# A change to a kernel

A Trainium2 kernel in Tile for eight cores. Each change is traced through the code before it is run; then its result is given, and at the end why.

## The inputs

From the reference program:

~~~python
D_MODEL = 1024
BATCH = 1
SEQ = 512
DEPTH = 1
DEC_BATCH = 1
DEC_SEQ = 512
PAST_LEN = 128
GRID_W = 64
N_MIXERS = 3
EPS = 1e-6
NA_HEADS = 16
NA_HEAD_DIM = D_MODEL // NA_HEADS
NA_MAX_KH = 8
NA_KW = 16
POOL_WINDOWS = (2, 4, 8, 16)
POOL_GROUPS = 4
POOL_GROUP_DIM = D_MODEL // POOL_GROUPS
GLA_HEADS = 4
GLA_DK = D_MODEL // 2
GLA_DV = D_MODEL
GLA_HEAD_K = GLA_DK // GLA_HEADS
GLA_HEAD_V = GLA_DV // GLA_HEADS
GLA_GATE_RANK = 16
GLA_GATE_TAU = 16.0
GLA_CHUNK = 64
GLA_IN_WIDTH = 2 * GLA_DK + 2 * GLA_DV + 2 * GLA_GATE_RANK
N_EXPERTS = 16
EC_CAPACITY = 2
D_EXPERT = 2048
kernel_name = 'hybrid_bidir_encoder_na_pool_gla_ec'
_drawn_inputs = setup_float32
def setup_float32(seed: int = 0) -> dict:
    key = jax.random.key(0)
    ks = jax.random.split(key, 24)
    n_a, n_b, n_c = _mixer_counts()
    nrm = jax.random.normal
    f32 = jnp.float32
    return {
        'x_prompt': nrm(ks[0], (BATCH, SEQ, D_MODEL), f32),
        'x_sample': nrm(ks[1], (DEC_BATCH, DEC_SEQ, D_MODEL), f32),
        'norm_mix_g': 1.0 + 0.02 * nrm(ks[2], (DEPTH, D_MODEL), f32),
        'norm_ffn_g': 1.0 + 0.02 * nrm(ks[3], (DEPTH, D_MODEL), f32),
        'final_norm_g': 1.0 + 0.02 * nrm(ks[4], (D_MODEL,), f32),
        'na_w_qkv': nrm(ks[5], (n_a, D_MODEL, 3 * D_MODEL), f32) * D_MODEL ** -0.5,
        'na_rpb': 0.02 * nrm(ks[6], (n_a, NA_HEADS, 2 * NA_MAX_KH - 1, 2 * NA_KW - 1), f32),
        'na_w_o': nrm(ks[7], (n_a, D_MODEL, D_MODEL), f32) * D_MODEL ** -0.5,
        'pool_w': nrm(ks[8], (n_b, POOL_GROUPS, POOL_GROUP_DIM, POOL_GROUP_DIM), f32) * POOL_GROUP_DIM ** -0.5,
        'pool_scale': 1.0 + 0.02 * nrm(ks[9], (n_b, D_MODEL), f32),
        'gla_w_in': nrm(ks[10], (n_c, D_MODEL, GLA_IN_WIDTH), f32) * D_MODEL ** -0.5,
        'gla_w_gate_f': nrm(ks[11], (n_c, GLA_GATE_RANK, GLA_DK), f32) * GLA_GATE_RANK ** -0.5,
        'gla_b_gate_f': 0.1 * nrm(ks[12], (n_c, GLA_DK), f32),
        'gla_w_gate_b': nrm(ks[13], (n_c, GLA_GATE_RANK, GLA_DK), f32) * GLA_GATE_RANK ** -0.5,
        'gla_b_gate_b': 0.1 * nrm(ks[14], (n_c, GLA_DK), f32),
        'gla_norm_g': 1.0 + 0.02 * nrm(ks[15], (n_c, GLA_DV), f32),
        'gla_w_o': nrm(ks[16], (n_c, GLA_DV, D_MODEL), f32) * GLA_DV ** -0.5,
        'router_w': nrm(ks[17], (DEPTH, D_MODEL, N_EXPERTS), f32) * D_MODEL ** -0.5,
        'moe_w_gate': nrm(ks[18], (DEPTH, N_EXPERTS, D_MODEL, D_EXPERT), f32) * D_MODEL ** -0.5,
        'moe_w_up': nrm(ks[19], (DEPTH, N_EXPERTS, D_MODEL, D_EXPERT), f32) * D_MODEL ** -0.5,
        'moe_w_down': nrm(ks[20], (DEPTH, N_EXPERTS, D_EXPERT, D_MODEL), f32) * D_EXPERT ** -0.5,
    }
def setup_float32(seed=0):
    import zlib
    import numpy as np
    out = dict(_drawn_inputs(seed))
    spreads = {}
    factors = {'norm_mix_g': 5.91, 'norm_ffn_g': 3.479, 'final_norm_g': 2.87, 'na_rpb': 7.863}
    for name, (base, spread) in spreads.items():
        noise = np.random.default_rng([zlib.crc32(name.encode()), seed]).standard_normal(out[name].shape)
        drawn = base * np.exp(spread * noise) if base else spread * noise
        out[name] = __import__('jax').numpy.asarray(drawn.astype(out[name].dtype))
    for name, factor in factors.items():
        out[name] = (out[name] * factor).astype(out[name].dtype)
    return out
def setup_inputs():
    return {k: jnp.asarray(v).astype(jnp.bfloat16) for k, v in setup_float32(0).items()}
~~~

## The kernel

This version passes the check below.

~~~python
import numpy as np
import ml_dtypes
from concourse import mybir
import concourse.bass as bass
from contextlib import ExitStack
A8 = ("core_a", "core_b", "hbm")
AF = mybir.ActivationFunctionType
ALU = mybir.AluOpType
AX = mybir.AxisListType
BF = mybir.dt.bfloat16
F16 = mybir.dt.float16
F32 = mybir.dt.float32
I32 = mybir.dt.int32
NEG = -1.0e30
MAGIC = 0x5F3759DF
def input_shard_spec():
    return {
        "na_rpb": (None, A8, None, None),
        "moe_w_gate": (None, A8, None, None),
        "moe_w_up": (None, A8, None, None),
        "moe_w_down": (None, A8, None, None),
    }
def _const_tables():
    p = np.arange(128)
    ident = np.eye(128, dtype=np.float32)
    same = (p[:, None] // 64 == p[None, :] // 64).astype(np.float32)
    fold = (p[:, None] % 64 == p[None, :] % 64).astype(np.float32)
    sel_e = [fold * (p[:, None] // 64 == e) for e in range(2)]
    pick = fold[:, 0:64]
    low = (511 - (np.arange(8)[None, :] * 64 + p[:, None] % 64)).astype(np.int32)
    masks = np.zeros((3, 128, 4, 8, 8), np.float32)
    for v, b in enumerate((0, 1, 3)):
        for row in range(128):
            col = 16 * b + 8 * (row // 64) + row % 8
            start = min(max(col - 8, 0), 48)
            key = 16 * b - 8 + np.arange(32)
            ok = (key >= start) & (key < start + 16)
            masks[v, row] = np.where(ok, 0.0, NEG).reshape(4, 1, 8)
    masks = masks.reshape(3, 128, 256).transpose(1, 0, 2).reshape(128, 768)
    sel = np.zeros((128, 8, 128), np.float32)
    for q in range(128):
        half, rq, c8 = q // 64, (q // 8) % 8, q % 8
        sel[15 - 8 * half - c8, 7 - rq, q] = 1.0
    sel = sel.reshape(128, 1024)
    iota = np.repeat((np.arange(128, dtype=np.float32) % 64)[None], 128, axis=0)
    f32 = np.concatenate([ident, same, sel_e[0], sel_e[1], fold, low.view(np.float32)], axis=1).astype(np.float32)
    b16 = np.concatenate([ident, iota, masks, sel], axis=1).astype(ml_dtypes.bfloat16)
    return f32, b16
SYNC = mybir.DependencyInfo(mybir.DependencyClass.Sync, mybir.DependencyReason.DATA)
DEPTH = 2
N_E = 12
ENG = mybir.EngineType
def kernel(tc, ins, outs):
    nc = tc.nc
    t_f32, t_b16 = _const_tables()
    c_f32 = nc.inline_tensor(t_f32, name="c_f32")
    c_b16 = nc.inline_tensor(t_b16, name="c_b16")
    rpb_pad = nc.dram_tensor("rpb_pad", [1, 1024], BF)
    groups = [list(range(8))]
    with ExitStack() as es:
        fix = es.enter_context(tc.sbuf_pool(name="fix", bufs=1))
        u_in = [fix.tile([128, 8, 512], BF, name=f"u_in{s}") for s in range(2)]
        y_in = [fix.tile([128, 8, 512], BF, name=f"y_in{s}") for s in range(2)]
        E = [fix.tile([128, 4096], BF, name=f"E{i}") for i in range(N_E)]
        at_in = [fix.tile([128, 8, 64], F16, name=f"at_in{s}") for s in range(2)]
        aff_in = [fix.tile([128, 8], F32, name=f"aff_in{s}") for s in range(2)]
        fin = [E[6 + s][:].rearrange("p (r f) -> p r f", r=8) for s in range(2)]
        coll = es.enter_context(
            tc.collective(
                replica_groups=groups,
                shared_outs=[t[:] for t in u_in + y_in + at_in + aff_in] + fin,
                sems=10,
            )
        )
        sems = list(coll.sems)
        wo = fix.tile([128, 8, 1024], BF, name="wo")
        AT = fix.tile([128, 8192], BF, name="AT")
        def carve(t, start, n_bytes, dt):
            v = t[:, start // 2:(start + n_bytes) // 2]
            return v if dt == BF else v.bitcast(dt)
        cf = fix.tile([128, 648], F32, name="cf")
        cb = fix.tile([128, 1024], BF, name="cb")
        id32, same, fold = cf[:, 0:128], cf[:, 128:256], cf[:, 512:640]
        sel_e = [cf[:, 256:384], cf[:, 384:512]]
        pick, low = cf[:, 512:576], cf[:, 640:648].bitcast(I32)
        idb, iota, masks = cb[:, 0:128], cb[:, 128:256], cb[:, 256:1024]
        id16 = fix.tile([128, 128], F16, name="id16")
        ones32 = fix.tile([128, 128], F32, name="ones32")
        gm = fix.tile([128, 8], BF, name="gm")
        gf_c = fix.tile([128, 8], BF, name="gf_c")
        wr = fix.tile([128, 8, 16], BF, name="wr")
        wr32 = fix.tile([128, 8, 16], F32, name="wr32")
        gfb = fix.tile([128, 512], BF, name="gfb")
        g3b = fix.tile([128, 512], BF, name="g3b")
        xown = [fix.tile([128, 512], BF, name=f"xown{s}") for s in range(2)]
        gmf = fix.tile([128, 8], F32, name="gmf")
        zer = fix.tile([1, 128], BF, name="zer")
        h = [fix.tile([128, 512], F32, name=f"h{s}") for s in range(2)]
        scr = fix.tile([128, 512], F32, name="scr")
        u = fix.tile([128, 512], BF, name="u")
        Pm = [fix.tile([128, 8, 64], BF, name=f"Pm{e}") for e in range(2)]
        dg16 = fix.tile([128, 8, 64], F16, name="dg16")
        xs = [[fix.tile([128, 8, 64], BF, name=f"xs{s}{e}") for e in range(2)] for s in range(2)]
        Cm = [fix.tile([128, 2, 8, 64], F16, name=f"Cm{s}") for s in range(2)]
        hidB = [fix.tile([128, 16, 64], BF, name=f"hidB{s}") for s in range(2)]
        oo = [[fix.tile([128, 512], BF, name=f"oo{s}{e}") for e in range(2)] for s in range(2)]
        jd = [hidB[0][:, 8 * i:8 * i + 8].rearrange("p a b -> p (a b)") for i in range(2)]
        ja = [fix.tile([128, 512], BF, name=f"ja{i}") for i in range(2)]
        keys = hidB[1][:].rearrange("p a b -> p (a b)").bitcast(F32)
        ao = fix.tile([128, 8, 64], F16, name="ao")
        mid2 = es.enter_context(tc.sbuf_pool(name="mid2", bufs=2))
        psum = es.enter_context(tc.psum_pool(name="psum", bufs=1))
        def ps(tag, shape, dt=F32):
            return psum.tile(shape, dt, name=tag, bufs={"q": 2, "s": 3}.get(tag, 1))
        xsb = [E[10 + s][:].rearrange("p (m d) -> p m d", m=4) for s in range(2)]
        xT = [t[:].rearrange("p a b -> p (a b)").rearrange("p (k t) -> p k t", k=8) for t in u_in]
        wraw = E[9][:, 0:3072].rearrange("p (k i f) -> p k i f", k=8, i=3)
        y0, y1 = [t[:].rearrange("p a b -> p (a b)") for t in y_in]
        whi = y0[:, 0:2048].rearrange("p (k f) -> p k f", k=8)
        wlo = y0[:, 2048:4096].rearrange("p (k f) -> p k f", k=8)
        wv = y1[:, 0:1024].bitcast(F16).rearrange("p (k f) -> p k f", k=8)
        rb = y1[:, 1024:2048].bitcast(F32)
        dg = [y1[:, 2048 + 1024 * s:3072 + 1024 * s].bitcast(F32) for s in range(2)]
        qs = carve(AT, 0, 2304, F32)
        ks = carve(AT, 2304, 2560, F32)
        vs = carve(AT, 4864, 1024, F16).rearrange("p (m f) -> p m f", m=4)
        pr = [carve(AT, 5888 + 1024 * i, 1024, F16).rearrange("p (a b) -> p a b", a=2) for i in range(2)]
        pn = [carve(AT, 7936 + 1024 * i, 1024, F16).rearrange("p (a b) -> p a b", a=2) for i in range(2)]
        pT = [carve(AT, 9984 + 1024 * i, 1024, F16).rearrange("p (a b) -> p a b", a=4) for i in range(2)]
        bias = carve(AT, 12032, 3072, BF).rearrange("p (h v f) -> p h v f", h=2, v=3)
        sel = AT[0:16, 7936 // 2:7936 // 2 + 1024].rearrange("p (a b) -> p a b", a=8)
        hk = AT[0:16, 9984 // 2:9984 // 2 + 960].rearrange("p (a b c) -> p a b c", a=2, b=15)
        junk = carve(AT, 5888, 2048, BF)
        stream = []
        def chain_dma(out, in_):
            d = nc.sync.dma_start(out=out, in_=in_)
            if len(stream) >= DEPTH:
                tc.add_manual_dep(d.ins, stream[-DEPTH].ins.name, SYNC, reason="keep the DMA queue short")
            stream.append(d)
        x_dram = [ins["x_prompt"][0], ins["x_sample"][0]]
        def load_x(s, *eng):
            xv = x_dram[s].rearrange("(r c) d -> r c d", r=8)
            for m in range(4):
                for hf in range(2):
                    c0 = (16 * m - 8 + 8 * hf) % 64
                    eng[hf].dma_start(out=xsb[s][hf * 64:hf * 64 + 64, m], in_=xv[:, c0:c0 + 8])
        def rsqrt_mean(ss, out, n, tag):
            ms = mid2.tile([128, n], F32, name=tag + "ms")
            nc.vector.tensor_scalar(ms[:], ss, 1.0 / 1024.0, 1e-6, op0=ALU.mult, op1=ALU.add)
            t = mid2.tile([128, n], I32, name=tag + "t")
            nc.vector.tensor_scalar(t[:], ms[:].bitcast(I32), 1, None, op0=ALU.logical_shift_right)
            y = mid2.tile([128, n], F32, name=tag + "y")
            nc.vector.tensor_scalar(y[:].bitcast(I32), t[:], -1.0, float(MAGIC), op0=ALU.mult, op1=ALU.add)
            hx = mid2.tile([128, n], F32, name=tag + "hx")
            nc.vector.tensor_scalar(hx[:], ms[:], -0.5, None, op0=ALU.mult)
            a = mid2.tile([128, n], F32, name=tag + "a")
            for it in range(2):
                dst = out if it == 1 else y[:]
                if n == 1:
                    nc.vector.scalar_tensor_tensor(a[:], y[:], y[:], hx[:], op0=ALU.mult, op1=ALU.mult)
                else:
                    nc.vector.tensor_tensor(a[:], y[:], y[:], op=ALU.mult)
                    nc.vector.tensor_tensor(a[:], a[:], hx[:], op=ALU.mult)
                nc.vector.scalar_tensor_tensor(dst, a[:], 1.5, y[:], op0=ALU.add, op1=ALU.mult)
        def transposes(s):
            for k in range(8):
                pt = ps("qsqss"[k % 5] if s == 0 else "q", [128, 512], BF)
                for m in range(4):
                    nc.tensor.transpose(pt[:, m * 128:(m + 1) * 128], xsb[s][:, m, k * 128:(k + 1) * 128], idb)
                if k % 2:
                    nc.scalar.copy(xT[s][:, k], pt[:])
                else:
                    nc.vector.tensor_copy(xT[s][:, k], pt[:])
                yield 0.4
        def weight_prep():
            nc.vector.tensor_copy(gmf[:], gm[:])
            for k in range(8):
                nc.vector.tensor_scalar(whi[:, k], wraw[:, k, 0:2].rearrange("p a b -> p (a b)"), gmf[:, k:k + 1], None, op0=ALU.mult)
            for k in range(8):
                nc.gpsimd.tensor_scalar(wv[:, k], wraw[:, k, 2], gmf[:, k:k + 1], None, op0=ALU.mult)
        def weight_prep_lo():
            for k in range(8):
                nc.vector.scalar_tensor_tensor(wlo[:, k], wraw[:, k, 0:2].rearrange("p a b -> p (a b)"), gmf[:, k:k + 1], whi[:, k],
                                               op0=ALU.mult, op1=ALU.subtract)
        rts = {}
        def token_squares(s):
            ss = mid2.tile([128, 4], F32, name="ss")
            for m in range(4):
                nc.scalar.activation(junk, xsb[s][:, m], AF.Square, accum_out=ss[:, m:m + 1])
            rts[s] = ss
        def token_scale(s):
            rt = mid2.tile([128, 4], F32, name="rt")
            rsqrt_mean(rts[s][:], rt[:], 4, "n1")
            nc.vector.tensor_tensor(dg[s].rearrange("p (a b) -> p a b", a=4), id32.unsqueeze(1).to_broadcast([128, 4, 128]),
                                    rt[:].unsqueeze(2).to_broadcast([128, 4, 128]), op=ALU.mult)
            rts[s] = rt
        def qkv(s):
            qp = [ps("q", [128, 512]) for _ in range(2)]
            for i in range(2):
                for k in range(8):
                    nc.tensor.matmul(qp[i][:], whi[:, k, i * 128:(i + 1) * 128], xT[s][:, k], start=k == 0, stop=False)
                    if k % 4 == 3:
                        yield 1.05
            if s == 0:
                bias_prep()
            rps = ps("c", [128, 512])
            nc.tensor.matmul(rps[:], ones32[:], dg[s], start=True, stop=True)
            nc.scalar.copy(rb, rps[:])
            yield 1.05
            for i in range(2):
                for k in range(8):
                    nc.tensor.matmul(qp[i][:], wlo[:, k, i * 128:(i + 1) * 128], xT[s][:, k], start=False, stop=k == 7)
                    if k % 4 == 3:
                        yield 1.05
                if i == 0:
                    nc.vector.scalar_tensor_tensor(qs[:, 0:512], qp[0][:], 0.125, rb, op0=ALU.mult, op1=ALU.mult)
                    nc.scalar.copy(qs[:, 512:576], qs[:, 0:64])
                else:
                    nc.vector.tensor_tensor(ks[:, 0:512], qp[1][:], rb, op=ALU.mult)
                    nc.scalar.copy(ks[:, 512:640], ks[:, 0:128])
            vp = ps("q", [128, 512])
            for m in range(4):
                for k in range(8):
                    nc.tensor.matmul(vp[:, m * 128:(m + 1) * 128], xT[s][:, k, m * 128:(m + 1) * 128], wv[:, k],
                                     start=k == 0, stop=k == 7)
                yield 0.55
            for m in range(4):
                nc.scalar.activation(vs[:, m], vp[:, m * 128:(m + 1) * 128], AF.Copy, scale=rts[s][:, m:m + 1])
        def bias_prep():
            for hd in range(2):
                bp = ps("s", [128, 8, 32])
                for r in range(8):
                    nc.tensor.matmul(bp[:], sel[:, r], hk[:, hd, r:r + 8], start=r == 0, stop=r == 7)
                for v in range(3):
                    nc.vector.tensor_tensor(
                        bias[:, hd, v].rearrange("p (k r j) -> p k r j", k=4, r=8),
                        bp[:].rearrange("p r (k j) -> p k r j", k=4),
                        masks[:, v * 256:(v + 1) * 256].rearrange("p (k r j) -> p k r j", k=4, r=8),
                        op=ALU.add,
                    )
        def attention(s, spare, pace):
            op = ps("o", [128, 4, 128])
            nmx = {}
            def scores(b):
                v = {0: 0, 3: 2}.get(b, 1)
                sp = [ps("s", [128, 256]), ps(spare if b % 2 else "s", [128, 256])]
                for hd in range(2):
                    nc.tensor.matmul(sp[hd][:], idb, bias[:, hd, v], start=True, stop=False)
                for hd in range(2):
                    hs = slice(hd * 64, hd * 64 + 64)
                    nc.tensor.matmul(sp[hd][:], qs[hs, b * 128 + 64:b * 128 + 192], ks[hs, b * 128:b * 128 + 256],
                                     start=False, stop=True)
                nm = mid2.tile([128, 2], F32, name="nm")
                sm = mid2.tile([128, 2], F32, name="sm")
                for hd in range(2):
                    nc.vector.tensor_reduce(nm[:, hd:hd + 1], sp[hd][:], axis=AX.X, op=ALU.max, negate=True)
                    nc.scalar.activation(pr[b % 2][:, hd], sp[hd][:], AF.Exp, bias=nm[:, hd:hd + 1], accum_out=sm[:, hd:hd + 1])
                nmx[b] = sm
            def normalise(b):
                rc = mid2.tile([128, 2], F32, name="rc")
                nc.vector.reciprocal(rc[:], nmx[b][:])
                for hd in range(2):
                    nc.vector.tensor_scalar(pn[b % 2][:, hd], pr[b % 2][:, hd], rc[:, hd:hd + 1], None, op0=ALU.mult)
            def flip(b):
                pp = ps("t", [128, 4, 128], F16)
                for hd in range(2):
                    for c in range(2):
                        nc.tensor.transpose(pp[:, hd * 2 + c], pn[b % 2][:, hd, c * 128:(c + 1) * 128], id16[:])
                nc.scalar.copy(pT[b % 2][:], pp[:])
            def values(b):
                for c in range(2):
                    for hd in range(2):
                        hs = slice(hd * 64, hd * 64 + 64)
                        nc.tensor.matmul(op[hs, b], vs[:, (b + c) % 4, hs], pT[b % 2][:, hd * 2 + c], start=c == 0, stop=c == 1)
            scores(0)
            yield 0.5 * pace
            scores(1)
            yield 1.5 * pace
            normalise(0)
            for b in range(4):
                flip(b)
                if b < 3:
                    normalise(b + 1)
                yield 0.5 * pace
                if b < 2:
                    scores(b + 2)
                yield 0.8 * pace
                values(b)
                yield 0.6 * pace
            for b in range(2):
                src = op[:, 2 * b:2 * b + 2].rearrange("p b (h r c) -> p (b h) r c", h=2, r=8)
                dst = ao[:].rearrange("p r (a c) -> p a r c", c=8)[:, 4 * b:4 * b + 4]
                nc.vector.tensor_copy(dst, src)
            coll.remote_dma_broadcast_einops(at_in[s][:], ao[:].rearrange("p r c -> p (r c)"), remote_sem=sems[s],
                                             rearrange="R p (S f) -> S p R f")
            coll.wait_inc(sems[s], 16, acquire=[at_in[s][:]])
        def route(s):
            yield 4.5
            mp = ps("c", [128, 512])
            for k in range(8):
                for hf in range(2):
                    nc.tensor.matmul(mp[hf * 64:hf * 64 + 64], at_in[s][:, k], wo[:, k, hf * 512:(hf + 1) * 512],
                                     start=k == 0, stop=k == 7)
            nc.vector.tensor_tensor(h[s][:], mp[:], xown[s][:], op=ALU.add)
            if s == 1:
                load_units(15, 17)
            yield 0.8
            tp = ps("c", [128, 4, 128])
            for k in range(4):
                nc.tensor.transpose(tp[:, k], h[s][:, k * 128:(k + 1) * 128], id32)
            hT = scr[:].rearrange("p (k t) -> p k t", k=4)
            ss = mid2.tile([128, 1], F32, name="ssn2")
            nc.scalar.activation(ja[0][:], h[s][:], AF.Square, accum_out=ss[:])
            nc.vector.tensor_copy(hT, tp[:])
            yield 0.8
            fp = ps("c", [128, 1])
            nc.tensor.matmul(fp[:], fold, ss[:], start=True, stop=True)
            r2 = mid2.tile([128, 1], F32, name="rn2")
            rsqrt_mean(fp[:], r2[:], 1, "n2")
            lp = ps("c", [64, 16])[:]
            for hf in range(2):
                for k in range(4):
                    nc.tensor.matmul(lp, hT[:, k, hf * 64:hf * 64 + 64], wr32[:, hf * 4 + k],
                                     start=hf + k == 0, stop=hf + k == 4)
            lmx = mid2.tile([64, 1], F32, name="lmx")
            nc.vector.tensor_reduce(lmx[:], lp, axis=AX.X, op=ALU.max, negate=True)
            lnm = mid2.tile([64, 1], F32, name="lnm")
            nc.vector.tensor_tensor(lnm[:], lmx[:], r2[0:64], op=ALU.mult)
            ex = mid2.tile([64, 16], F32, name="ex")
            esum = mid2.tile([64, 1], F32, name="esum")
            nc.scalar.activation(ex[:], lp, AF.Exp, scale=r2[0:64], bias=lnm[:], accum_out=esum[:])
            er = mid2.tile([64, 1], F32, name="er")
            nc.vector.reciprocal(er[:], esum[:])
            aff = mid2.tile([64, 16], F32, name="aff")
            nc.vector.tensor_scalar(aff[:], ex[:], er[:], None, op0=ALU.mult)
            coll.remote_dma_broadcast_einops(aff_in[s][:], aff[:], remote_sem=sems[2 + s], rearrange="R c (S e) -> S (e c) R", sizes={"e": 2})
            coll.wait_inc(sems[2 + s], 16, acquire=[aff_in[s][:]])
            nc.vector.scalar_tensor_tensor(u[:], h[s][:], r2[:], gfb[:], op0=ALU.mult, op1=ALU.mult)
            coll.remote_dma_broadcast_einops(u_in[s][:], u[:], remote_sem=sems[4 + s], repeat="R p f -> S p R f")
            coll.wait_inc(sems[4 + s], 16, acquire=[u_in[s][:]])
            yield 5.0 if s == 0 else 6.0
            kc = mid2.tile([128, 8], F32, name="kc")
            nc.vector.tensor_scalar(kc[:], aff_in[s][:], 1e-30, None, op0=ALU.max)
            key = mid2.tile([128, 8], F32, name="key")
            nc.vector.scalar_tensor_tensor(key[:].bitcast(I32), kc[:].bitcast(I32), -512, low,
                                           op0=ALU.bitwise_and, op1=ALU.bitwise_or)
            dk = scr[:].rearrange("p (a b) -> p a b", a=8)
            nc.vector.tensor_tensor(dk, pick.unsqueeze(1).to_broadcast([128, 8, 64]),
                                    key[:].unsqueeze(2).to_broadcast([128, 8, 64]), op=ALU.mult)
            nkey = mid2.tile([128, 8], F32, name="nkey")
            nc.vector.tensor_scalar(nkey[:], key[:], -1.0, None, op0=ALU.mult)
            nc.vector.tensor_tensor(dg16[:], pick.unsqueeze(1).to_broadcast([128, 8, 64]),
                                    aff_in[s][:].unsqueeze(2).to_broadcast([128, 8, 64]), op=ALU.mult)
            yield 1.2
            rk = mid2.tile([128, 8], F32, name="rk")
            rka = mid2.tile([128, 4], F32, name="rka")
            ka = ps("c", [128, 512])
            nc.tensor.matmul(ka[:], same, scr[:], start=True, stop=True)
            nc.scalar.copy(keys, ka[:])
            for r in range(4):
                nc.scalar.activation(ja[r % 2][:], ka[:], AF.Sign, bias=nkey[:, r:r + 1], accum_out=rka[:, r:r + 1])
                nc.vector.tensor_scalar(jd[r % 2], keys, key[:, 4 + r:5 + r], 0.0, op0=ALU.is_gt, op1=ALU.add,
                                        accum_out=rk[:, 4 + r:5 + r])
            nc.vector.tensor_scalar(rk[:, 0:4], rka[:], 0.5, 255.5, op0=ALU.mult, op1=ALU.add)
            yield 4.5
            rp2 = ps("c", [128, 2, 8])
            for e in range(2):
                nc.tensor.matmul(rp2[:, e], sel_e[e], rk[:], start=True, stop=True)
            for e in range(2):
                nc.vector.tensor_tensor(Pm[e][:], iota[:, 0:64].unsqueeze(1).to_broadcast([128, 8, 64]),
                                        rp2[:, e].unsqueeze(2).to_broadcast([128, 8, 64]), op=ALU.is_equal)
            yield 1.2
            gp = [[ps("s", [128, 256]), ps("s", [128, 256])], [ps("s", [128, 256]), ps("q", [128, 256])]]
            for e in range(2):
                for k in range(4):
                    for r in range(8):
                        for hf in range(2):
                            hs = slice(hf * 64, hf * 64 + 64)
                            nc.tensor.matmul(gp[e][hf][:, k * 64:k * 64 + 64], u_in[s][hs, r, k * 128:(k + 1) * 128], Pm[e][hs, r],
                                             start=r == 0, stop=r == 7)
                nc.vector.tensor_copy(xs[s][e][:, 0:4].rearrange("p k f -> p (k f)"), gp[e][0][:])
                nc.scalar.copy(xs[s][e][:, 4:8].rearrange("p k f -> p (k f)"), gp[e][1][:])
            cp = [ps("q", [128, 8, 64]), ps("c", [128, 8, 64])]
            for r in range(8):
                for e in range(2):
                    hs = slice(e * 64, e * 64 + 64)
                    for hf in range(2):
                        nc.tensor.matmul(cp[e ^ hf][hf * 64:hf * 64 + 64, r], Pm[e][hs, r], dg16[hs, r], start=True, stop=True)
            nc.scalar.copy(Cm[s][:, 0], cp[0][:])
            nc.vector.tensor_copy(Cm[s][:, 1], cp[1][:])
        order = [(0, kind, f) for f in range(4) for kind in "gud"]
        order += [(1, kind, f) for f in range(4) for kind in "gu"] + [(1, "d", f) for f in range(4)]
        late = [AT[:, 0:4096], AT[:, 4096:8192], u_in[0][:].rearrange("p a b -> p (a b)"),
                wo[:, 0:4].rearrange("p a b -> p (a b)"), wo[:, 4:8].rearrange("p a b -> p (a b)"),
                u_in[1][:].rearrange("p a b -> p (a b)")]
        places = [t[:] for t in E] + late + [t[:] for t in E[:6]]
        units = {}
        def load_units(i0, i1):
            for i in range(i0, i1):
                e, kind, f = order[i]
                t = places[i]
                if kind == "d":
                    v = t.rearrange("p (k f) -> p k f", k=4)
                    src = ins["moe_w_down"][0, e].rearrange("(k p) f -> p k f", p=128)[:, f * 4:f * 4 + 4]
                    step = 2
                else:
                    v = t.rearrange("p (k f) -> p k f", k=8)
                    nm_ = "moe_w_gate" if kind == "g" else "moe_w_up"
                    src = ins[nm_][0, e].rearrange("(k p) f -> p k f", p=128)[:, :, f * 512:(f + 1) * 512]
                    step = 4
                for a in range(2):
                    chain_dma(v[:, a * step:(a + 1) * step], src[:, a * step:(a + 1) * step])
                units[order[i]] = v
        def gate_up(e, f, s, hd):
            gu = ps("s", [128, 2, 256])
            for a, kind in enumerate("gu"):
                w = units[(e, kind, f)]
                for ft in range(4):
                    for k in range(8):
                        nc.tensor.matmul(gu[:, a, ft * 64:ft * 64 + 64], w[:, k, ft * 128:(ft + 1) * 128], xs[s][e][:, k],
                                         start=k == 0, stop=k == 7)
                    if ft % 2:
                        yield 0.53
            sg = mid2.tile([128, 256], F32, name="sg")
            nc.scalar.activation(sg[:], gu[:, 0], AF.Silu)
            nc.vector.tensor_tensor(hd.rearrange("p a b -> p (a b)"), sg[:], gu[:, 1], op=ALU.mult)
        def down(e, f, s, hd, dp):
            w = units[(e, "d", f)]
            for ft in range(4):
                for hf in range(2):
                    half = hf ^ e
                    nc.tensor.matmul(dp[half * 64:half * 64 + 64], hd[:, ft], w[:, ft, hf * 512:(hf + 1) * 512],
                                     start=f + ft == 0, stop=f + ft == 6)
                if ft % 2:
                    yield 0.53
        def keep_out(s, e, dp):
            for hf in range(2):
                half = slice((hf ^ e) * 64, (hf ^ e) * 64 + 64)
                if hf:
                    nc.scalar.copy(oo[s][hf][half], dp[half])
                else:
                    nc.vector.tensor_copy(oo[s][hf][half], dp[half])
        def expert_a(s):
            dp = ps("o", [128, 512])
            hds = {}
            for f in range(5):
                if f < 4:
                    hds[f] = mid2.tile([128, 4, 64], BF, name="hidA")
                    yield from gate_up(0, f, s, hds[f][:])
                if f > 0:
                    yield from down(0, f - 1, s, hds[f - 1][:], dp)
            keep_out(s, 0, dp)
        def expert_b_up(s, fs):
            for f in fs:
                yield from gate_up(1, f, s, hidB[s][:, f * 4:f * 4 + 4])
        def expert_b_down(s, dp, fs):
            for f in fs:
                yield from down(1, f, s, hidB[s][:, f * 4:f * 4 + 4], dp)
        def combine(s, tags):
            ys = E[8 + s][:].rearrange("p (r f) -> p r f", r=8)
            for r in range(8):
                yp = ps(tags[r % len(tags)], [128, 512])
                for hf in range(2):
                    nc.tensor.matmul(yp[hf * 64:hf * 64 + 64], Cm[s][:, hf, r], oo[s][hf][:], start=True, stop=True)
                if r % 2:
                    nc.scalar.copy(ys[:, r], yp[:])
                else:
                    nc.vector.tensor_copy(ys[:, r], yp[:])
                yield 0.53
            coll.remote_dma_broadcast_einops(y_in[s][:], ys.rearrange("p r f -> p (r f)"), remote_sem=sems[6 + s],
                                             rearrange="R p (S f) -> S p R f")
            coll.wait_inc(sems[6 + s], 16, acquire=[y_in[s][:]])
        def finish(s):
            yield 5.0
            zp = ps("c", [128, 512])
            for r in range(8):
                nc.tensor.matmul(zp[:], idb, y_in[s][:, r], start=r == 0, stop=r == 7)
            nc.vector.tensor_tensor(h[s][:], zp[:], h[s][:], op=ALU.add)
            ss = mid2.tile([128, 1], F32, name="ssn3")
            fo = E[10][:, s * 512:(s + 1) * 512]
            nc.scalar.activation(fo, h[s][:], AF.Square, accum_out=ss[:])
            yield 1.4
            fp = ps("c", [128, 1])
            nc.tensor.matmul(fp[:], fold, ss[:], start=True, stop=True)
            r3 = mid2.tile([128, 1], F32, name="rn3")
            rsqrt_mean(fp[:], r3[:], 1, "n3")
            nc.vector.scalar_tensor_tensor(fo, h[s][:], r3[:], g3b[:], op0=ALU.mult, op1=ALU.mult)
            coll.remote_dma_broadcast_einops(fin[s], fo, remote_sem=sems[8 + s], repeat="R p f -> S p R f")
            coll.wait_inc(sems[8 + s], 16, acquire=[fin[s]])
            ov = outs[s][0].rearrange("(r c) d -> c r d", r=8)
            for hf in range(2):
                nc.sync.dma_start(out=ov[:, :, hf * 512:(hf + 1) * 512], in_=fin[s][hf * 64:hf * 64 + 64])
        def drain(*gens):
            for g in gens:
                for _ in g:
                    pass
        def chained(*gens):
            for g in gens:
                yield from g
        def call(fn, *args):
            fn(*args)
            return
            yield
        def interleave(main, filler):
            credit = 0.0
            for want in main:
                credit += want
                while credit > 0:
                    got = next(filler, None)
                    if got is None:
                        break
                    credit -= got
        with tc.manual_schedule(engines={ENG.PE, ENG.Activation, ENG.DVE, ENG.Pool, ENG.SP}):
            nc.scalar.dma_start(out=cb[:, 0:128], in_=c_b16[:, 0:128])
            load_x(0, nc.sync, nc.scalar)
            pid = nc.sync.partition_id()
            nc.scalar.dma_start(out=gm[:], in_=ins["norm_mix_g"][0].rearrange("(k p) -> p k", p=128))
            for i in range(3):
                nc.sync.dma_start(
                    out=wraw[:, :, i],
                    in_=ins["na_w_qkv"][0][:, bass.ds(pid * 128 + 1024 * i, 128)].rearrange("(k p) f -> p k f", p=128),
                )
            nc.sync.dma_start(out=cf[:], in_=c_f32[:, :])
            load_x(1, nc.sync, nc.sync)
            nc.sync.dma_start(out=cb[:, 128:1024], in_=c_b16[:, 128:1024])
            nc.gpsimd.memset(ones32[:], 1.0)
            nc.gpsimd.memset(zer[:], 0.0)
            nc.gpsimd.dma_start(out=rpb_pad[:, 16:946], in_=ins["na_rpb"][0].rearrange("h a b -> (h a b)").unsqueeze(0))
            nc.gpsimd.dma_start(out=rpb_pad[:, 0:16], in_=zer[:, 0:16])
            nc.gpsimd.dma_start(out=rpb_pad[:, 946:1024], in_=zer[:, 0:78])
            nc.gpsimd.dma_start(out=sel, in_=c_b16[0:16, 1024:2048].rearrange("p (a b) -> p a b", a=8))
            for hd in range(2):
                nc.gpsimd.dma_start(
                    out=hk[:, hd],
                    in_=bass.AP(tensor=rpb_pad, offset=16 + hd * 465 - 8, ap=[[1, 16], [31, 15], [1, 32]]),
                )
            nc.gpsimd.dma_start(out=gf_c[:], in_=ins["norm_ffn_g"][0].rearrange("(k p) -> p k", p=128))
            nc.gpsimd.dma_start(out=wr[:], in_=ins["router_w"][0].rearrange("(k p) e -> p k e", p=128))
            for s in range(2):
                for hf in range(2):
                    nc.sync.dma_start(out=xown[s][hf * 64:hf * 64 + 64], in_=x_dram[s][bass.ds(pid * 64, 64), hf * 512:(hf + 1) * 512])
            for q in range(4):
                chain_dma(wo[:, q * 2:q * 2 + 2], ins["na_w_o"][0].rearrange("(k p) f -> p k f", p=128)[:, q * 2:q * 2 + 2])
            load_units(0, 9)
            nc.vector.tensor_copy(id16[:], idb)
            drain(transposes(0))
            weight_prep()
            token_squares(0)
            weight_prep_lo()
            load_units(9, 10)
            token_scale(0)
            token_squares(1)
            for g_t, src in ((gfb, ins["norm_ffn_g"][0]), (g3b, ins["final_norm_g"])):
                for hf in range(2):
                    nc.gpsimd.dma_start(out=g_t[hf * 64:hf * 64 + 64], in_=src[hf * 512:(hf + 1) * 512].partition_broadcast(64))
            nc.gpsimd.tensor_tensor(wr32[:], wr[:], gf_c[:].unsqueeze(2).to_broadcast([128, 8, 16]), op=ALU.mult)
            drain(qkv(0))
            token_scale(1)
            fill = chained(transposes(1), call(load_units, 10, 12), qkv(1), attention(1, "q", 1.0))
            interleave(attention(0, "c", 0.35), fill)
            interleave(route(0), fill)
            drain(fill)
            load_units(12, 15)
            fill = chained(expert_a(0), expert_b_up(0, [0, 1]))
            interleave(route(1), fill)
            load_units(17, 18)
            drain(fill)
            drain(expert_a(1))
            load_units(18, 24)
            drain(expert_b_up(0, [2]), expert_b_up(1, [0, 1, 2]), expert_b_up(0, [3]), expert_b_up(1, [3]))
            dps = [ps("o", [128, 512]), ps("t", [128, 512])]
            drain(expert_b_down(0, dps[0], range(4)))
            keep_out(0, 1, dps[0])
            fill = expert_b_down(1, dps[1], range(4))
            interleave((0.2 for _ in combine(0, "qsqss")), fill)
            drain(fill)
            keep_out(1, 1, dps[1])
            f0 = finish(0)
            next(f0)
            next(f0)
            drain(combine(1, "qsqss"))
            drain(f0)
            drain(finish(1))
~~~

## The check

Each version is built for the chip and then run in the instruction-level simulator with its race detector on. The run must end, and the outputs must be finite and agree with the reference within bounds. A version can fail by a data race, a semaphore race, a deadlock, NaN or inf, wrong values, a read of memory that it has not written, or a refusal by the build. The simulator fills memory that was never written with NaN and refuses most reads of bytes that still belong to an earlier tile. Tile gives a tile its slot at its first write; tiles of one tag take their slots in the order in which the code first writes them, while other ready work may be reordered; a deadlock over slots is found when the kernel is built. The race detector takes semaphore waits and drains, with what follows from them, as order. Queue order serves between TensorE's matmuls and transposes, except in the row-tile case below; on another engine it does not order a compute instruction's write after an earlier compute instruction's read, whatever the distance. It also counts as data races, when nothing orders them, two engines on one PSUM bank and 32-partition quadrant, reads included; two matmuls from different row tiles of one tiling mode into one bank and quadrant; and two Pool instructions in which different Q7 cores both read or both write the same 16 partitions, the cores being counted from each operand's start partition. A wait on an engine's compute instruction covers its earlier compute instructions. Most reads of SBUF or PSUM bytes last written under another tensor's name are refused, padding included.

## Change 1, to the kernel above

~~~diff
--- before.py
+++ after.py
@@ -104,7 +104,7 @@
         Cm = [fix.tile([128, 2, 8, 64], F16, name=f"Cm{s}") for s in range(2)]
         hidB = [fix.tile([128, 16, 64], BF, name=f"hidB{s}") for s in range(2)]
         oo = [[fix.tile([128, 512], BF, name=f"oo{s}{e}") for e in range(2)] for s in range(2)]
-        jd = [hidB[0][:, 8 * i:8 * i + 8].rearrange("p a b -> p (a b)") for i in range(2)]
+        jd = [scr[:, 256 * i:256 * i + 256].bitcast(BF) for i in range(2)]
         ja = [fix.tile([128, 512], BF, name=f"ja{i}") for i in range(2)]
         keys = hidB[1][:].rearrange("p a b -> p (a b)").bitcast(F32)
         ao = fix.tile([128, 8, 64], F16, name="ao")
@@ -295,7 +295,7 @@
                                              rearrange="R p (S f) -> S p R f")
             coll.wait_inc(sems[s], 16, acquire=[at_in[s][:]])
         def route(s):
-            yield 4.5
+            yield 3.5
             mp = ps("c", [128, 512])
             for k in range(8):
                 for hf in range(2):
@@ -338,7 +338,7 @@
             nc.vector.scalar_tensor_tensor(u[:], h[s][:], r2[:], gfb[:], op0=ALU.mult, op1=ALU.mult)
             coll.remote_dma_broadcast_einops(u_in[s][:], u[:], remote_sem=sems[4 + s], repeat="R p f -> S p R f")
             coll.wait_inc(sems[4 + s], 16, acquire=[u_in[s][:]])
-            yield 5.0 if s == 0 else 6.0
+            yield 3.5 if s == 0 else 4.5
             kc = mid2.tile([128, 8], F32, name="kc")
             nc.vector.tensor_scalar(kc[:], aff_in[s][:], 1e-30, None, op0=ALU.max)
             key = mid2.tile([128, 8], F32, name="key")
@@ -362,7 +362,7 @@
                 nc.vector.tensor_scalar(jd[r % 2], keys, key[:, 4 + r:5 + r], 0.0, op0=ALU.is_gt, op1=ALU.add,
                                         accum_out=rk[:, 4 + r:5 + r])
             nc.vector.tensor_scalar(rk[:, 0:4], rka[:], 0.5, 255.5, op0=ALU.mult, op1=ALU.add)
-            yield 4.5
+            yield 0.6 if s == 0 else 3.5
             rp2 = ps("c", [128, 2, 8])
             for e in range(2):
                 nc.tensor.matmul(rp2[:, e], sel_e[e], rk[:], start=True, stop=True)
@@ -390,7 +390,7 @@
             nc.vector.tensor_copy(Cm[s][:, 1], cp[1][:])
         order = [(0, kind, f) for f in range(4) for kind in "gud"]
         order += [(1, kind, f) for f in range(4) for kind in "gu"] + [(1, "d", f) for f in range(4)]
-        late = [AT[:, 0:4096], AT[:, 4096:8192], u_in[0][:].rearrange("p a b -> p (a b)"),
+        late = [u_in[0][:].rearrange("p a b -> p (a b)"), AT[:, 0:4096], AT[:, 4096:8192],
                 wo[:, 0:4].rearrange("p a b -> p (a b)"), wo[:, 4:8].rearrange("p a b -> p (a b)"),
                 u_in[1][:].rearrange("p a b -> p (a b)")]
         places = [t[:] for t in E] + late + [t[:] for t in E[:6]]
@@ -440,8 +440,8 @@
                     nc.scalar.copy(oo[s][hf][half], dp[half])
                 else:
                     nc.vector.tensor_copy(oo[s][hf][half], dp[half])
-        def expert_a(s):
-            dp = ps("o", [128, 512])
+        def expert_a(s, after=None):
+            dp = ps("o" if s else "q", [128, 512])
             hds = {}
             for f in range(5):
                 if f < 4:
@@ -449,6 +449,8 @@
                     yield from gate_up(0, f, s, hds[f][:])
                 if f > 0:
                     yield from down(0, f - 1, s, hds[f - 1][:], dp)
+                if f == 3 and after:
+                    yield from after
             keep_out(s, 0, dp)
         def expert_b_up(s, fs):
             for f in fs:
@@ -559,9 +561,11 @@
             fill = chained(transposes(1), call(load_units, 10, 12), qkv(1), attention(1, "q", 1.0))
             interleave(attention(0, "c", 0.35), fill)
             interleave(route(0), fill)
-            drain(fill)
-            load_units(12, 15)
-            fill = chained(expert_a(0), expert_b_up(0, [0, 1]))
+            load_units(12, 13)
+            a0 = expert_a(0, expert_b_up(0, [0]))
+            interleave((0.4 * want for want in fill), a0)
+            load_units(13, 15)
+            fill = chained(a0, expert_b_up(0, [1]))
             interleave(route(1), fill)
             load_units(17, 18)
             drain(fill)
~~~

### Trace

1. The hunks, in order.
- `jd` moves from `hidB[0]` to two views of `scr`, each 256 fp32 columns = 512 bf16.
- The yields in `route` fall: 4.5 to 3.5; 5.0/6.0 to 3.5/4.5; 4.5 to 0.6 (s=0) or 3.5 (s=1).
- `late` is rotated: unit 12 goes to `u_in[0]`, 13 and 14 to the halves of `AT`. Units 15, 16 (`wo`) and 17 (`u_in[1]`) are unchanged.
- `expert_a` puts `dp` in tag "q" for s=0 and "o" for s=1, and takes `after`, run at f==3.
- The driver loads unit 12 before the rest of `fill`, interleaves that rest with `a0`, loads 13 and 14, then runs `route(1)` against `chained(a0, expert_b_up(0, [1]))`.

2. `jd` on `scr`. Could `jd` destroy `dk` too early? `dk` is written to `scr`, and its only reader is `nc.tensor.matmul(ka[:], same, scr[:], ...)`. The `jd` writes come later and read `keys`, copied from `ka`, so they follow that matmul through data; Tile also tracks the overlap inside the one tile. Nobody reads `jd`. The next use of `scr` is `hT` in `route(1)`, which rewrites all 512 columns before its matmuls read them. `keys` holds 1024 bf16 = 512 fp32, the output 512 bf16: shapes match, and a bf16 SBUF output is legal for VectorE. No space is added.

3. Why `hidB[0]` had to be freed: `expert_b_up(0, [0])` now writes `hidB[0]` columns 0:4 before the ranking of `route(1)` writes `jd`. With `jd` gone, only `keys` in `hidB[1]` remains from the ranking. `hidB[1]` is written by `expert_b_up(1, ...)` only after `drain(expert_a(1))`. No overlap.

4. Where does `fill` stand when `a0` begins? Attention(0) wants (0.5+1.5+4·1.9)·0.35 = 3.36. `transposes(1)` gives 8·0.4 = 3.2, so the ninth pull passes `call(load_units, 10, 12)` and reaches the first 1.05 of `qkv(1)`.
`route(0)` then wants 3.5, 0.8, 0.8, 3.5, 1.2, 0.6, 1.2, cumulative 3.5, 4.3, 5.1, 8.6, 9.8, 10.4, 11.6. `qkv(1)` has eight more 1.05 yields (8.4) and four of 0.55, total 10.6. At 10.4 the pulls reach exactly 10.6; at 11.6 they finish `qkv(1)`, run `scores(0)` (11.1) and `scores(1)` (12.6). Thus `qkv(1)` is complete before the gather of `route(0)`.

5. Could "q" deadlock? `qkv(1)` holds two "q" tiles, so a live `dp` would make three in two slots. By step 4 both `qp` and `vp` have had their last reads before `a0` starts. The `gp[1][1]` and `cp[0]` tiles of `route(0)` are also evacuated before `a0`. The danger is absent by count.

6. First interleave with `a0`. Attention(1) has twelve yields left, 7.6·0.4 = 3.04. Each `a0` yield is 0.53, so six pulls: four for `gate_up(0,0)`, two into `gate_up(0,1)`. `dp` is first written in `down(0,0)`, after eight yields, so it is not yet live. `scores(3)`, which takes a "q", therefore finds room.
Tag "s": one `gu` is live across pulls; `scores(2)` takes two "s" and `scores(3)` one, so at most three of three. Their readers, the max and the Exp, are issued inside `scores` without a yield. This closes by `{"q": 2, "s": 3}`. Tag "o" holds only attention(1)'s `op`, since `dp` of s=0 went to "q".

7. Could `a0` reach `after` before unit 13 is registered, giving a `KeyError` on `units[(1,"u",0)]`? `after` starts after 4+6+6+6 = 22 yields, and only six were pulled before `load_units(13, 15)`. Units 12 = (1,g,0) and 13 = (1,u,0) both exist by then.

8. `interleave(route(1), fill)`: `a0` has 28 yields in all (22, four in `after`, two in the last `down`), so 22 remain = 11.66, then `expert_b_up(0,[1])` 2.12, together 13.78. That last one needs units 14 = (1,g,1) and 15 = (1,u,1); `load_units(15, 17)` runs right after `mp`, following the first yield of 3.5, well before 11.66.
`route(1)` wants 3.5, 4.3, 5.1, 9.6, 10.8, 14.3, 15.5 cumulative. By 14.3 `fill` is exhausted, so `keep_out` has read `dp` before `gp` and `cp` take "q". Even the tag's whole demand then is within two slots.

9. Overwrites by the moved loads. Unit 12 overwrites `u_in[0]` after the `gp` matmuls, its last readers, which themselves follow `coll.wait_inc(sems[4 + s], 16, acquire=[u_in[s][:]])`. All remote arrivals are therefore in. Its earlier use as `xT[0]` ended in `qkv(0)`. Units 13 and 14 overwrite `AT` after the interleave has run attention(1) to its end, including `values(3)` and the `ao` copies. Unit 15/16 follow `mp`, unit 17 follows `route(1)`; both unchanged.

10. Does unit 12, issued ahead of attention(1)'s broadcast, close a cycle between queues? It waits on `gp` of `route(0)` and the DMA two back in `stream`. Those need at0, aff0 and u0 only, all sent earlier by every core. The order at0, aff0, u0, at1 is kept: before the change attention(1) also ended after `route(0)` (20.2 of fill against 18). The first six `a0` pulls need units 0, 1, 3 and 4, loaded long before. The internals of `coll` are not printed, but no edge is reversed.

11. `hidA`: two buffers; `hds[f]` is written after `down(f-2)` has read its predecessor, so two live. `dp` accumulation: start at f+ft==0, stop at 6 once per half, alone in its "q" bank, so no other `first_mm` clears its bits; the Trainium skill's page on PSUM scopes that clear to one bank and the quadrants written. `expert_a(1)` takes "o" after attention(1) evacuated `op`, and `dps` follow its `keep_out`.

12. Forecast: no fault follows from any hunk. The riskiest new access is the held `dp` in "q" next to `qkv(1)`; the count of 10.6 pulled against 11.6 wanted, with `dp` first written only after eight `a0` yields, closes it. The next is `jd` over `scr`, closed by the `keys` chain behind the `ka` matmul. The version should pass.

Verdict before the run: it passes the check (chance of passing: 88 in 100).

### Result

The version passed the check.

## Why change 1 passed

A near version deadlocked:

~~~text
concourse.bass_interp.DeadlockException: Deadlock detected!
Tile o_1000 (needed by I-1191, InstMatmult from kernel.py::432) is waiting for a slot of tag 'o' (without tag= or offset=, a tile's tag is its name) of pool 'psum' (bufs=1); all of that tag's slots are held by o_787.
If the tiles on a line above must be live at the same time, raise bufs= for their tag or give some of them another tag.
Core 0, ins I-1192, InstMatmult from kernel.py::432 deadlocked waiting for instruction I-1191, InstMatmult from kernel.py::432 to start in instruction I-1192
[cut]
~~~

From that version to this one:

~~~diff
--- before.py
+++ after.py
@@ -105,5 +105,5 @@
         hidB = [fix.tile([128, 16, 64], BF, name=f"hidB{s}") for s in range(2)]
         oo = [[fix.tile([128, 512], BF, name=f"oo{s}{e}") for e in range(2)] for s in range(2)]
-        jd = [hidB[0][:, 8 * i:8 * i + 8].rearrange("p a b -> p (a b)") for i in range(2)]
+        jd = [scr[:, 256 * i:256 * i + 256].bitcast(BF) for i in range(2)]
         ja = [fix.tile([128, 512], BF, name=f"ja{i}") for i in range(2)]
         keys = hidB[1][:].rearrange("p a b -> p (a b)").bitcast(F32)
@@ -442,5 +442,5 @@
                     nc.vector.tensor_copy(oo[s][hf][half], dp[half])
         def expert_a(s, after=None):
-            dp = ps("o", [128, 512])
+            dp = ps("o" if s else "q", [128, 512])
             hds = {}
             for f in range(5):
@@ -564,5 +564,5 @@
             load_units(12, 13)
             a0 = expert_a(0, expert_b_up(0, [0]))
-            interleave(fill, a0)
+            interleave((0.4 * want for want in fill), a0)
             load_units(13, 15)
             fill = chained(a0, expert_b_up(0, [1]))
~~~

The easiest place to break was tag "o", which has one slot. Attention(1) holds it from its first `values` until the `ao` copies after its last yield, and `expert_a(0)`, whose first pull comes shortly before that `values`, runs on into that span.

In the near version `dp = ps("o", [128, 512])` and `interleave(fill, a0)` meet there. The remaining wants of 7.6 give 15 pulls of 0.53, and the ninth pull issues the first matmul of `down(0, 0)`, which first writes `dp`. The message shows o_1000 waiting on o_787, which is likely attention(1)'s `op`. That slot is freed only after `values` matmuls which stand later in the same manually scheduled TensorE order. The build finds this cycle, so no program reaches a chip.

Here `(0.4 * want for want in fill)` lowers the wants to 3.04, hence six pulls, so `dp` is unwritten until attention(1) has ended. `ps("o" if s else "q", [128, 512])` also takes it off the one-slot tag. By the counts either line alone would break this cycle; not run.

The deciding rule comes from the message and the stated check: a tile takes a slot at its first write and, if all of that tag's slots are held, waits until a holder is released. The kernel before the change drained `fill` before `expert_a(0)`.

The trace in hindsight. The forecast was right. Step 6 decided it: 12 yields worth 7.6 become 3.04, six pulls, against a first write of `dp` on the ninth; its "`dp` of s=0 went to "q"" gives the second guard. Recounting steps 4 and 8 gives the same totals: 10.6 against 11.6, and 13.78 against 14.3.

Step 10 is false in a detail: "The first six `a0` pulls need units 0, 1, 3 and 4". Pulls five and six run only the "g" half of `gate_up(0, 1)`, so six pulls need units 0, 1 and 3; unit 4 is first read on the seventh. The conclusion stands.

The pass settles the doubts on tag "q" and on queue cycles for the simulator. Step 10 rested in part on unprinted internals of `coll`.

To carry over. When a change interleaves two generators on one in-order engine, count the pulls up to each new tile's first write and compare with where the current holder of that tag is last read. Under a manual schedule that fixes the engine's order, a one-slot tag deadlocks if the holder's remaining matmuls stand behind that write.
